# The high pass of the split-precision weight matmul: operands taken from the staged full-precision weights

A Trainium2 kernel in raw Bass, reviewed for correctness before it was run.

## The reference

~~~python
import jax, jax.numpy as jnp
from jax import lax
import numpy as np
D_MODEL = 2048
BATCH = 1
SEQ = 256
DEPTH = 2
N_A_LAYERS = DEPTH // 2
N_B_LAYERS = DEPTH - N_A_LAYERS
GLA_HEADS = 4
GLA_QK_DIM = D_MODEL // 2
GLA_V_DIM = D_MODEL
GLA_DK = GLA_QK_DIM // GLA_HEADS
GLA_DV = GLA_V_DIM // GLA_HEADS
GLA_GATE_RANK = 16
GLA_GATE_TAU = 16.0
GLA_CHUNK = 64
GLA_IN_DIM = 2 * GLA_QK_DIM + 2 * GLA_V_DIM + GLA_GATE_RANK
SB_HEADS = 16
SB_HEAD_DIM = D_MODEL // SB_HEADS
SB_DIM = SB_HEADS * SB_HEAD_DIM
SB_Q_BLOCK = 128
D_FF = 4 * D_MODEL
N_MOD = 6
DEEPNORM_ALPHA = (2.0 * DEPTH) ** 0.25
DEEPNORM_BETA = (8.0 * DEPTH) ** -0.25
LN_EPS = 1e-5
RMS_EPS = 1e-5
kernel_name = "yoco_gla_stickbreaking_deepnorm_adaln"
def layer_norm(x, g, b):
    xf = x.astype(jnp.float32)
    mu = jnp.mean(xf, axis=-1, keepdims=True)
    xc = xf - mu
    var = jnp.mean(xc * xc, axis=-1, keepdims=True)
    return (xc * lax.rsqrt(var + LN_EPS) * g.astype(jnp.float32) + b.astype(jnp.float32)).astype(x.dtype)
def gla_mixer(h, w_in, w_gate_up, b_gate, norm_g, w_out):
    B, T, _ = h.shape
    n_chunks = T // GLA_CHUNK
    proj = h @ w_in
    q, k, v, r, gl = jnp.split(
        proj, [GLA_QK_DIM, 2 * GLA_QK_DIM, 2 * GLA_QK_DIM + GLA_V_DIM, 2 * GLA_QK_DIM + 2 * GLA_V_DIM], axis=-1)
    log_a = jax.nn.log_sigmoid((gl @ w_gate_up + b_gate).astype(jnp.float32)) / GLA_GATE_TAU
    def to_chunks(t, d):
        return t.astype(jnp.float32).reshape(B, n_chunks, GLA_CHUNK, GLA_HEADS, d).transpose(0, 3, 1, 2, 4)
    qc = to_chunks(q, GLA_DK) * (GLA_DK ** -0.5)
    kc = to_chunks(k, GLA_DK)
    vc = to_chunks(v, GLA_DV)
    bc = jnp.cumsum(to_chunks(log_a, GLA_DK), axis=3)
    b_last = bc[:, :, :, -1:, :]
    q_dec = qc * jnp.exp(bc)
    k_intra = kc * jnp.exp(-bc)
    k_state = kc * jnp.exp(b_last - bc)
    chunk_decay = jnp.exp(b_last[:, :, :, 0, :])
    causal = jnp.tril(jnp.ones((GLA_CHUNK, GLA_CHUNK), dtype=jnp.float32))
    scores = jnp.einsum('bhncd,bhnsd->bhncs', q_dec, k_intra) * causal
    o_intra = jnp.einsum('bhncs,bhnse->bhnce', scores, vc)
    def step(state, xs):
        qd, ks, vv, dec = xs
        o = jnp.einsum('bhcd,bhde->bhce', qd, state)
        state = state * dec[..., None] + jnp.einsum('bhcd,bhce->bhde', ks, vv)
        return state, o
    xs = (jnp.moveaxis(q_dec, 2, 0), jnp.moveaxis(k_state, 2, 0),
          jnp.moveaxis(vc, 2, 0), jnp.moveaxis(chunk_decay, 2, 0))
    s0 = jnp.zeros((B, GLA_HEADS, GLA_DK, GLA_DV), jnp.float32)
    _, o_inter = lax.scan(step, s0, xs)
    o = o_intra + jnp.moveaxis(o_inter, 0, 2)
    o = o.transpose(0, 2, 3, 1, 4).reshape(B, T, GLA_HEADS, GLA_DV)
    o = o * lax.rsqrt(jnp.mean(o * o, axis=-1, keepdims=True) + RMS_EPS) * norm_g.astype(jnp.float32)
    o = o.reshape(B, T, GLA_V_DIM) * jax.nn.silu(r.astype(jnp.float32))
    return o.astype(h.dtype) @ w_out
def shared_kv(x, cs, kv_ada_w, kv_ada_b, w_kv):
    B, T, _ = x.shape
    mod = (cs @ kv_ada_w + kv_ada_b)[:, None, :]
    shift, scale = jnp.split(mod, 2, axis=-1)
    kv = (x * (1.0 + scale) + shift) @ w_kv
    k, v = jnp.split(kv, 2, axis=-1)
    return (k.reshape(B, T, SB_HEADS, SB_HEAD_DIM), v.reshape(B, T, SB_HEADS, SB_HEAD_DIM))
def stick_breaking_attention(q, k, v):
    B, T, H, dh = q.shape
    nb = T // SB_Q_BLOCK
    qf = (q.astype(jnp.float32) * (dh ** -0.5)).reshape(B, nb, SB_Q_BLOCK, H, dh).transpose(1, 0, 3, 2, 4)
    kf = k.astype(jnp.float32).transpose(0, 2, 1, 3)
    vf = v.astype(jnp.float32).transpose(0, 2, 1, 3)
    k_pos = jnp.arange(T)
    def block(args):
        qb, start = args
        q_pos = start + jnp.arange(SB_Q_BLOCK)
        mask = k_pos[None, :] < q_pos[:, None]
        z = jnp.einsum('bhqd,bhkd->bhqk', qb, kf)
        log_beta = jax.nn.log_sigmoid(z)
        log_not = jnp.where(mask, log_beta - z, 0.0)
        later = lax.cumsum(log_not, axis=3, reverse=True) - log_not
        a = jnp.where(mask, jnp.exp(log_beta + later), 0.0)
        return jnp.einsum('bhqk,bhkd->bhqd', a, vf)
    starts = jnp.arange(nb) * SB_Q_BLOCK
    o = lax.map(block, (qf, starts))
    return o.transpose(1, 0, 3, 2, 4).reshape(B, T, H * dh).astype(q.dtype)
def sb_mixer(h, k, v, w_q, w_out):
    B, T, _ = h.shape
    q = (h @ w_q).reshape(B, T, SB_HEADS, SB_HEAD_DIM)
    return stick_breaking_attention(q, k, v) @ w_out
def sq_relu_mlp(h, w1, b1, w2, b2):
    u = jax.nn.relu(h @ w1 + b1)
    return (u * u) @ w2 + b2
def setup_inputs(seed: int = 0) -> dict:
    key = jax.random.key(seed)
    ks = jax.random.split(key, 24)
    def nrm(k, shape, std):
        return jax.random.normal(k, shape, jnp.float32) * std
    d = D_MODEL
    gla_col_scale = jnp.concatenate([
        jnp.ones((2 * GLA_QK_DIM,), jnp.float32),
        jnp.full((GLA_V_DIM,), DEEPNORM_BETA, jnp.float32),
        jnp.ones((GLA_V_DIM + GLA_GATE_RANK,), jnp.float32)])
    kv_col_scale = jnp.concatenate([
        jnp.ones((SB_DIM,), jnp.float32), jnp.full((SB_DIM,), DEEPNORM_BETA, jnp.float32)])
    return {
        "x": nrm(ks[0], (BATCH, SEQ, d), 1.0),
        "c": nrm(ks[1], (BATCH, d), 1.0),
        "ada_w": nrm(ks[2], (DEPTH, d, N_MOD * d), 0.1 * d ** -0.5),
        "ada_b": nrm(ks[3], (DEPTH, N_MOD * d), 0.01),
        "ln_g": 1.0 + nrm(ks[4], (DEPTH, 2, d), 0.02),
        "ln_b": nrm(ks[5], (DEPTH, 2, d), 0.02),
        "gla_w_in": nrm(ks[6], (N_A_LAYERS, d, GLA_IN_DIM), d ** -0.5) * gla_col_scale,
        "gla_w_gate_up": nrm(ks[7], (N_A_LAYERS, GLA_GATE_RANK, GLA_QK_DIM), GLA_GATE_RANK ** -0.5),
        "gla_b_gate": nrm(ks[8], (N_A_LAYERS, GLA_QK_DIM), 0.5),
        "gla_norm_g": 1.0 + nrm(ks[9], (N_A_LAYERS, GLA_DV), 0.02),
        "gla_w_out": nrm(ks[10], (N_A_LAYERS, GLA_V_DIM, d), DEEPNORM_BETA * GLA_V_DIM ** -0.5),
        "kv_ada_w": nrm(ks[11], (d, 2 * d), 0.1 * d ** -0.5),
        "kv_ada_b": nrm(ks[12], (2 * d,), 0.01),
        "w_kv": nrm(ks[13], (d, 2 * SB_DIM), d ** -0.5) * kv_col_scale,
        "sb_w_q": nrm(ks[14], (N_B_LAYERS, d, SB_DIM), d ** -0.5),
        "sb_w_out": nrm(ks[15], (N_B_LAYERS, SB_DIM, d), DEEPNORM_BETA * SB_DIM ** -0.5),
        "mlp_w1": nrm(ks[16], (DEPTH, d, D_FF), d ** -0.5),
        "mlp_b1": nrm(ks[17], (DEPTH, D_FF), 0.02),
        "mlp_w2": nrm(ks[18], (DEPTH, D_FF, d), DEEPNORM_BETA * D_FF ** -0.5),
        "mlp_b2": nrm(ks[19], (DEPTH, d), 0.02),
    }
def reference(x, c, ada_w, ada_b, ln_g, ln_b, gla_w_in, gla_w_gate_up, gla_b_gate, gla_norm_g,
              gla_w_out, kv_ada_w, kv_ada_b, w_kv, sb_w_q, sb_w_out, mlp_w1, mlp_b1, mlp_w2, mlp_b2):
    cs = jax.nn.silu(c)
    k_shared = None
    v_shared = None
    for l in range(DEPTH):
        mod = (cs @ ada_w[l] + ada_b[l])[:, None, :]
        sh_a, sc_a, g_a, sh_m, sc_m, g_m = jnp.split(mod, N_MOD, axis=-1)
        h = x * (1.0 + sc_a) + sh_a
        if l < N_A_LAYERS:
            y = gla_mixer(h, gla_w_in[l], gla_w_gate_up[l], gla_b_gate[l], gla_norm_g[l], gla_w_out[l])
        else:
            if k_shared is None:
                k_shared, v_shared = shared_kv(x, cs, kv_ada_w, kv_ada_b, w_kv)
            j = l - N_A_LAYERS
            y = sb_mixer(h, k_shared, v_shared, sb_w_q[j], sb_w_out[j])
        x = layer_norm(DEEPNORM_ALPHA * x + (1.0 + g_a) * y, ln_g[l, 0], ln_b[l, 0])
        h = x * (1.0 + sc_m) + sh_m
        y = sq_relu_mlp(h, mlp_w1[l], mlp_b1[l], mlp_w2[l], mlp_b2[l])
        x = layer_norm(DEEPNORM_ALPHA * x + (1.0 + g_m) * y, ln_g[l, 1], ln_b[l, 1])
    return x
_drawn_inputs = setup_inputs
def setup_inputs(seed=0):
    import zlib
    import numpy as np
    out = dict(_drawn_inputs(seed))
    spreads = {}
    factors = {'ada_b': 4.379,
     'gla_norm_g': 25.36,
     'kv_ada_w': 4.094,
     'kv_ada_b': 25.624,
     'mlp_b1': 4.353,
     'mlp_b2': 2.965}
    for name, (base, spread) in spreads.items():
        noise = np.random.default_rng([zlib.crc32(name.encode()), seed]).standard_normal(out[name].shape)
        drawn = base * np.exp(spread * noise) if base else spread * noise
        out[name] = __import__('jax').numpy.asarray(drawn.astype(out[name].dtype))
    for name, factor in factors.items():
        out[name] = (out[name] * factor).astype(out[name].dtype)
    return out
~~~

## The kernel before

This version passed the check below.

Parts that the change does not touch are left out, as marked.

~~~python
import concourse.bass as bass
import numpy as np
from concourse import mybir
from collections import defaultdict
from contextlib import ExitStack
P = 128
D = 2048
SEQ = 256
TOK = SEQ // P
KT = D // P
FF = 4 * D
RANK = 16
TAU = 16.0
CHUNK = 64
NCH = SEQ // CHUNK
GLA_H = 4
GLA_DK = D // 2 // GLA_H
GLA_DV = D // GLA_H
GJ = D // 2 // P
SB_H = 16
DH = D // SB_H
ALPHA = 4.0 ** 0.25
EPS = 1e-5
TW = 1024
SW = 512
ST = 8
BODY = 16
RING = 4
# ... lines 29 to 36 left out
N_TILES = _at
MODS = ["lead", "lead", "g_a0", "sh_m0", "sc_m0", "g_m0", "sh_k", "sc_k", "sh_a1", "sc_a1",
        "g_a1", "sh_m1", "sc_m1", "g_m1"]
MOD = {n: KT * i for i, n in enumerate(MODS)}
N_MODT = KT * len(MODS)
LEAD, LEAD_BUFS = 2 * KT, 8
LEAD_MODS = 4
LEAD_TILES = 3
MOD_AT = {8: tuple(range(1, 16, 2)), 6: (1, 4, 6, 9, 12, 14), 4: (1, 5, 9, 13), 2: (6, 14), 0: ()}
SCHEDULE = [("gv", 0, 4, 8), ("go", 0, 2, 6), ("u0", 0, 8, 6), ("d0", 0, 4, 6), ("d0", 64, 1, 2), ("d0", 80, 3, 6),
            ("aq", 0, 4, 6), ("av", 0, 2, 2), ("ao", 0, 2, 4), ("u1", 0, 4, 4), ("u1", 64, 12, 0)]
HALF_BODY, HALF_BODY_MODS = 8, 4
PLAN = {T0["gq1"]: (LEAD, HALF_BODY_MODS)}
# ... lines 50 to 57 left out
N_GLA_TURNED = 4
H_GLA, H_GLAO, H_M0, H_Q, H_KV, H_M1 = range(6)
PAIRS = KT // 2
Z_AT = [T0["ak"] + 15 + 6 * p for p in range(SB_H // 2)]
HEAD_AT = [T0["av"] + 8 * (p // 2) + 12 + p % 2 for p in range(SB_H // 2)]
HEAD_SPLIT_AT = [T0["av"] + 28 + p for p in range(4)] + [T0["ao"] + i for i in (1, 2, 9, 10)]
O_AT = [T0["gr"] + i for i in (3, 5, 8, 10)]
SILU_AT = [T0["gr"] + i for i in (16, 19, 27, 35)]
GLAO_AT = [T0["gr"] + i for i in (24, 25, 26, 27, 31)] + [T0["go"] + i for i in (0, 7, 8)]
LAST_PARTS = [(0, (0, 1)), (1, (0,)), (1, (1,))]
WARM = 20
PRE = 2
def build_kernel(nc, tiles, mods, c_t, x_rows, mod_b, ln_t, b1_t, bg_t, w_gl, wgu, normg_t, ln_rows, b2_rows, out):
    F32, F32R, BF16 = mybir.dt.float32, mybir.dt.float32r, mybir.dt.bfloat16
    ACT, ALU = mybir.ActivationFunctionType, mybir.AluOpType
    ctx = ExitStack()
    with ctx:
        def sb(name, shape, dt=F32):
            return ctx.enter_context(nc.sbuf_tensor(name, shape, dt))
        def sem(name):
            return ctx.enter_context(nc.semaphore(name))
        raw = sb("raw", [P, RING, TW])
        w_hi = sb("w_hi", [P, RING, TW], F32R)
        w_lo = sb("w_lo", [P, RING, TW], F32R)
        mod_w = sb("mod_w", [P, 2, D])
        cs = sb("cs", [P, D])
        X = sb("X", [P, TOK, D])
        h_hi = sb("h_hi", [P, KT, SEQ], F32R)
        h_lo = sb("h_lo", [P, KT, SEQ], F32R)
        R = sb("R", [P, 8 * D])
        G = sb("G", [P, D])
        S = sb("S", [P, D])
# ... lines 90 to 110 left out
        ps = ctx.enter_context(nc.psum_tensor("ps", [P, 8, 512], F32))
# ... lines 112 to 114 left out
        KK = [R[:, kk_at[n]:kk_at[n + 1]].rearrange("p (j t) -> p j t", j=GJ) for n in range(NCH)]
        bc_f, tmp_f = R[:, 4 * D:5 * D], R[:, 5 * D:6 * D]
        reset_f, wgu_f = R[:, 3 * D:4 * D], R[0:RANK, 2 * D:2 * D + D // 2]
        SC = R[:, kk_at[NCH]:kk_at[NCH] + D].rearrange("p (h s t) -> p h s t", h=GLA_H, s=TOK)
# ... lines 119 to 129 left out
        ZW = SEQ + P
# ... lines 131 to 163 left out
        g_rows = nc.dram_tensor("g_rows", (4, KT, P), F32, kind="Internal").ap()
# ... lines 165 to 169 left out
        HALF_AT = {2 * i: i for i in range(HALF_BODY_MODS)}
        def mod_positions(per_body):
            return {j: i for i, j in enumerate(MOD_AT[per_body])}
        CONSTS, SETUP = 11, 80
        GATE_BANK = [4, 2, 4, 2]
        HALF_END = [[T0[n] + k * (h + 1) for h in range(2)] for n, k in (("go", 16), ("d0", 64), ("ao", 16), ("d1", 64))]
        LN_LOADS = [32, 64, 96, 128]
        @block.sync
        def _(sp):
            sp.dma_start(c_col[:, 0, :], c_t).then_inc(c_loaded, 16)
            sp.dma_start(mod_bt[:], mod_b).then_inc(mod_b_loaded, 16)
            def load_tile(t, slot, first=False):
                if not first:
                    sp.wait_ge(lo_ready, t - RING + 1)
                sp.dma_start(raw[:, slot, :], tiles[bass.ds(t, 1), :, :].rearrange("a p n -> p (a n)"))\
                  .then_inc(raw_loaded[slot], 16)
            def load_mod(a, slot, first=False):
                if not first:
                    sp.wait_ge(mod_done, a - 1)
                sp.dma_start(mod_w[:, slot, :], mods[bass.ds(a, 1), :, :].rearrange("a p n -> p (a n)"))\
                  .then_inc(mod_loaded[slot], 16)
            def body(t, a, per_body, at=None, n=BODY):
                at = at or mod_positions(per_body)
# ... lines 193 to 224 left out
        def _(pool):
# ... lines 226 to 228 left out
            nc.gpsimd.affine_select(out=ident[:], in_=ident[:], compare_op=ALU.not_equal, fill=1.0, base=0,
                                    pattern=[[-1, P]], channel_multiplier=1).then_inc(diag_made, 1)
            for dst, src in ((lnt, ln_t), (b1t, b1_t), (bgt, bg_t), (normg, normg_t)):
                pool.dma_start(dst[:], src).then_inc(setup_loaded, 16)
            pool.dma_start(wgu_f, wgu).then_inc(setup_loaded, 16)
            nc.gpsimd.memset(keep_sum[:], 1.0).then_inc(consts_made, 1)
# ... lines 235 to 278 left out
        def _(act):
            steps = [0]
            def link(ins):
                steps[0] += 1
                ins.then_inc(act_step, 1)
                act.wait_ge(act_step, steps[0])
            def split_tile(t, slot, lap, first=False):
                act.wait_ge(raw_loaded[slot], 16 * lap)
                if not first:
                    act.wait_ge(tile_used, t - RING + 1)
                nc.scalar.activation(w_hi[:, slot, :], raw[:, slot, :], ACT.Copy).then_inc(hi_ready, 1)
            H = defaultdict(list)
            def body(t, hooks=None, lap0=None, skip=0, n=BODY):
# ... lines 292 to 298 left out
            def loop(t_first, n, make_hooks):
                with act.Fori(0, n) as b:
                    body(t_first + BODY * b, make_hooks(b), t_first // RING + (BODY // RING) * b)
            def rows_out(done, par, dst, s=None):
                def f():
                    act.wait_ge(tile_used, done)
                    if s is not None:
                        act.wait_ge(blocks_turned, s)
                    nc.scalar.activation(dst, ps[:, 2 * par:2 * par + 2, :], ACT.Copy).then_inc(rows_copied, 1)
                return f
            def staged():
                return rows_buf.rearrange("p (a n) -> p a n", a=TOK)
            def relu(s, i, layer, first=False):
                def f():
                    act.wait_ge(blocks_turned, s + 1)
# ... lines 314 to 320 left out
                return f
            def keep_turned(s, dst, scale=1.0):
                def f():
                    act.wait_ge(blocks_turned, s + 1)
                    nc.scalar.activation(dst, ps[:, 6:8, :].rearrange("p a n -> p (a n)"), ACT.Copy, scale=scale)\
                      .then_inc(turned_act, 1)
                return f
            def h_full_pair(occ, pr, co=None):
# ... lines 329 to 332 left out
                for i in range(2):
                    kt = 2 * pr + i
                    dst, src = full[:, i * SEQ:(i + 1) * SEQ], ps[:, h_bank(occ, pr), i * SEQ:(i + 1) * SEQ]
                    if occ == H_GLAO:
                        g = kt % (GLA_DV // P)
                        ins = nc.scalar.activation(dst, src, ACT.Identity, scale=normg[:, g:g + 1])
                    else:
                        ins = nc.scalar.activation(dst, src, ACT.Identity, scale=co[:, 0, kt:kt + 1], bias=co[:, 1, kt:kt + 1])
                ins.then_inc(h_full, 1)
            def h_split_pair(occ, pr, used=None):
# ... lines 343 to 345 left out
                full = turned_buf[:, (pr % 2) * 512:(pr % 2 + 1) * 512]
                nc.scalar.activation(h_hi[:, 2 * pr:2 * pr + 2, :], full.rearrange("p (a t) -> p a t", a=2), ACT.Copy)\
                  .then_inc(h_hi_ready, 1)
            def h_pair(occ, pr, co=None, used=None):
# ... lines 350 to 367 left out
            def norm_scale(occ, t=None):
                for tok in range(TOK):
# ... lines 370 to 373 left out
                    nc.scalar.activation(rstd[:, tok:tok + 1], rstd[:, tok:tok + 1], ACT.Exp, scale=-0.5).then_inc(rstd_ready, 1)
            def ln_of_exp(dst, src, done):
                link(nc.scalar.activation(dst, src, ACT.Abs))
                link(nc.scalar.activation(dst, dst, ACT.Exp, scale=-1.0))
                nc.scalar.activation(dst, dst, ACT.Ln, bias=1.0).then_inc(done, 1)
            nc.scalar.preload_act_table_set("natural_log_exp_and_others")
            act.wait_ge(c_loaded, 16)
# ... lines 381 to 391 left out
            for pr in range(PAIRS):
                act.wait_ge(lead_coef, pr + 1)
                for kt in (2 * pr, 2 * pr + 1):
                    ins = nc.scalar.activation(xT[:, kt, :], xT[:, kt, :], ACT.Identity, scale=coef[:, 0, kt:kt + 1], bias=coef[:, 1, kt:kt + 1])
                ins.then_inc(h_full, 1)
                act.wait_ge(h_full, pr + 1)
                nc.scalar.activation(h_hi[:, 2 * pr:2 * pr + 2, :], xT[:, 2 * pr:2 * pr + 2, :], ACT.Copy).then_inc(h_hi_ready, 1)
                for i in range(LEAD_TILES):
                    t = LEAD_TILES * pr + i
# ... lines 401 to 421 left out
            def decays3():
                act.wait_ge(bc_ready, 2)
                nc.scalar.activation(flat(gEks), tmp_f, ACT.Exp, scale=1.0 / TAU).then_inc(decay_ready, 1)
            def v_out(i, dst, t):
                return rows_out(t + ST * (i + 1), i % 2, dst[:, :, i * SW:(i + 1) * SW])
            def scores_out():
                act.wait_ge(scores_done, 1)
                act.wait_ge(sc_cleared, 1)
                nc.scalar.activation(SC[:, :, 0, P:SEQ], ps[:, 4:8, P:SEQ], ACT.Copy).then_inc(scores_copied, 1)
            K, V, RR, O = T0["gq1"], T0["gv"], T0["gr"], T0["go"]
            rows3 = lambda v: v.rearrange("p (a n) -> p a n", a=TOK)
            for j, (bank, dst) in enumerate(((2, gla_rows[1]), (0, gla_rows[0]), (4, gla_rows[2]))):
                def f(j=j, bank=bank, dst=dst):
                    act.wait_ge(tile_used, K - LEAD_TILES + j + 1)
                    nc.scalar.activation(rows3(dst), ps[:, bank:bank + 2, :], ACT.Copy).then_inc(rows_copied, 1)
                H[K + j].append(f)
            for at, f in ((4, gate_log), (5, gate_log2), (6, gate_log3), (9, decays1), (10, decays2), (12, decays3)):
# ... lines 439 to 484 left out
            def mlp(layer):
                up, down, s = T0[f"u{layer}"], T0[f"d{layer}"], TURNED0[f"u{layer}"]
                def hooks(b, first=False):
                    i, t = 2 * b, up + BODY * b
                    late = {10: [rows_out(t + 8, 0, staged(), s + i)], 14: [relu(s + i, i, layer, first)]}
# ... lines 490 to 495 left out
                loop(up + BODY, 7, lambda b: hooks(b + 1))
                def split_src(kt, slot, m, made):
                    def f():
                        act.wait_ge(tile_used, m)
                        act.wait_ge(squared, 16 * layer + made)
                        nc.scalar.activation(h_hi[:, slot:slot + 2, :], R[:, bass.ds(kt * SEQ, 2 * SEQ)].rearrange("p (a t) -> p a t", a=2),
                                             ACT.Copy).then_inc(src_hi, 1)
                    return f
# ... lines 504 to 516 left out
            Q, K, V, O = T0["aq"], T0["ak"], T0["av"], T0["ao"]
            h_start(H_Q, 3, Q, coef2)
            for i in range(8):
                t = Q + 8 * i
                dst, scale = (qT, DH ** -0.5) if i < 4 else (kT, 1.0)
                H[t + 10].append(rows_out(t + 8, i % 2, staged(), TURNED0["aq"] + i))
                H[t + 14].append(keep_turned(TURNED0["aq"] + i, dst[:, 4 * (i % 4):4 * (i % 4) + 4, :].rearrange("p h t -> p (h t)"), scale))
            H[Q + 21].append(gate_row_out(2))
            for pr in range(PAIRS):
# ... lines 526 to 549 left out
            def o_split(p):
                def f():
                    act.wait_ge(head_kept, p + 1)
                    act.wait_ge(tile_used, V + 24 + p + 1)
                    nc.scalar.activation(h_hi[:, 2 * p:2 * p + 2, :], qT[:, 2 * p:2 * p + 2, :], ACT.Copy).then_inc(head_hi, 1)
                return f
            for p in range(SB_H // 2):
# ... lines 557 to 566 left out
        def _(dve):
            steps = [0]
            def link(ins):
                steps[0] += 1
                ins.then_inc(dve_step, 1)
                dve.wait_ge(dve_step, steps[0])
            def split_tile(t, slot, first=False):
                dve.wait_ge(hi_ready, t + 1)
                if not first:
                    dve.wait_ge(tile_used, t - RING + 1)
                nc.vector.tensor_tensor(w_lo[:, slot, :], raw[:, slot, :], w_hi[:, slot, :].bitcast(F32), ALU.subtract)\
                  .then_inc(lo_ready, 1)
            def mod_tile(a, buf, loaded, lap):
# ... lines 580 to 582 left out
            H = defaultdict(list)
# ... lines 584 to 608 left out
            def h_pair(occ, pr):
                dve.wait_ge(h_hi_ready, PAIRS * occ + pr + 1)
                full = turned_buf[:, (pr % 2) * 512:(pr % 2 + 1) * 512]
                nc.vector.tensor_tensor(h_lo[:, 2 * pr:2 * pr + 2, :], full.rearrange("p (a t) -> p a t", a=2),
                                        h_hi[:, 2 * pr:2 * pr + 2, :].bitcast(F32), ALU.subtract).then_inc(h_lo_ready, 1)
            def h_start(occ, t):
                for pr in range(2, PAIRS):
# ... lines 616 to 675 left out
            def update_hooks(l, t):
                pieces = [update_piece(l, q, m) for q in range(4) for m in (True, False)]
                for j, f in enumerate(pieces):
                    H[t + j].append(f)
# ... lines 680 to 692 left out
            def lead_h(pr):
                dve.wait_ge(h_hi_ready, pr + 1)
                nc.vector.tensor_tensor(h_lo[:, 2 * pr:2 * pr + 2, :], xT[:, 2 * pr:2 * pr + 2, :],
                                        h_hi[:, 2 * pr:2 * pr + 2, :].bitcast(F32), ALU.subtract).then_inc(h_lo_ready, 1)
            def lead_tile(t):
                split_tile(t, t % RING, first=t < RING)
# ... lines 699 to 762 left out
                                            incl[0:CHUNK, 0:CHUNK].unsqueeze(1).to_broadcast([CHUNK, GLA_H, CHUNK]), ALU.mult)
                    ins = nc.vector.tensor_tensor(SC[:, :, st, st * P + CHUNK:(st + 1) * P], ps[:, 4:8, hi],
                                                  incl[:, CHUNK:P].unsqueeze(1).to_broadcast([P, GLA_H, CHUNK]), ALU.mult)
                ins.then_inc(scores_masked, 1)
            K, V, RR, O = T0["gq1"], T0["gv"], T0["gr"], T0["go"]
            for at, f in ((3, gate_logits), (7, log_sigmoid), (8, running_sums), (10, sums_to_end), (15, gla_keys(0)),
                          (19, gla_keys(1)), (20, gla_decayed), (23, gla_queries(0)), (27, gla_queries(1)),
                          (32, scores_masked_out)):
                H[K + at].append(f)
            def o_gate(i):
                def f():
                    o = gO[:, :, i * SW:(i + 1) * SW]
                    dve.wait_ge(r_taken, i + 1)
                    dve.wait_ge(o_copied, i + 1)
                    nc.vector.tensor_tensor(o, o, rows_buf.rearrange("p (a n) -> p a n", a=TOK), ALU.mult).then_inc(o_ready, 1)
                return f
            for i in range(4):
                H[SILU_AT[i] + 2].append(o_gate(i))
            H[RR + 5].append(lambda: gate_column(0, "g_a0"))
            for pr in range(PAIRS):
                H[GLAO_AT[pr] + 4].append(lambda pr=pr: h_pair(H_GLAO, pr))
            for j, f in half0(0, ALPHA).items():
                H[O + 16 + j] += f
            body(K, LEAD, 0, None, {j: H.get(K + j, []) for j in range(HALF_BODY)}, at=HALF_AT, n=HALF_BODY)
            for i in range(6):
                run(V + BODY * i)
            make_coef(coef, "sc_m0", "sh_m0", 0)
            normalise(0, ALPHA, T0["u0"], H_M0)
            def mlp(layer):
                up, down, s, l = T0[f"u{layer}"], T0[f"d{layer}"], TURNED0[f"u{layer}"], 2 * layer
                def square(i):
                    def f():
                        dve.wait_ge(turned_act, s - N_GLA_TURNED + i + 1)
                        nc.vector.tensor_tensor(R[:, bass.ds(i * TW, TW)], turned_buf, turned_buf, ALU.mult).then_inc(squared, 1)
                    return f
                def hooks(b):
                    return {15: [square(2 * b)], 7: [square(2 * b - 1)]}
                h_start(H_M0 if layer == 0 else H_M1, up)
                update_hooks(l, up + 7)
                H[up + 15].append(square(0))
                run(up, skip=PRE)
                if layer == 0:
                    loop(up + BODY, 7, lambda b: hooks(b + 1))
                else:
                    loop(up + BODY, 3, lambda b: hooks(b + 1))
                    loop(up + 4 * BODY, 4, lambda b: hooks(b + 4))
                def split_src(kt, slot, m, made):
                    def f():
                        dve.wait_ge(src_hi, m)
                        dve.wait_ge(squared, 16 * layer + made)
                        nc.vector.tensor_tensor(h_lo[:, slot:slot + 2, :], R[:, bass.ds(kt * SEQ, 2 * SEQ)].rearrange("p (a t) -> p a t", a=2),
                                                h_hi[:, slot:slot + 2, :].bitcast(F32), ALU.subtract).then_inc(src_lo, 1)
                    return f
                def bias_rows():
                    dve.wait_ge(g_loaded, 16 * (2 + 2 * layer))
                    dve.wait_ge(b2_loaded, 16 * (layer + 1))
                    dve.wait_ge(x_updated, l + 1)
                    link(nc.vector.tensor_tensor(S[:], S[:], G[:], ALU.mult))
                def add_bias(tok):
                    return lambda: link(nc.vector.scalar_tensor_tensor(X[:, tok, :], X[:, tok, :], ALPHA, S[:], ALU.mult, ALU.add))
                for half in range(2):
                    t = down + 64 * half
                    m = 64 * layer + 32 * half
                    def src_hooks(b, m=m, made=16):
                        return {j: [split_src(16 * b + j, j, m + 8 * b + j // 2 + 1, made)] for j in range(0, BODY, 2)}
                    if half == 0:
                        extra = {7: [square(15)], 8: [lambda: gate_column(1 + 2 * layer, f"g_m{layer}")]}
                    else:
                        extra = merge({1: [bias_rows], 3: [add_bias(0)], 5: [add_bias(1)]}, half0(1 + 2 * layer, 1.0))
                    run(t, merge(src_hooks(0, made=4), extra))
                    loop(t + BODY, 3, lambda b: src_hooks(b + 1))
            mlp(0)
            make_coef(coef, "sc_k", "sh_k", 1)
            make_coef(coef2, "sc_a1", "sh_a1", 1)
            normalise(1, 1.0, T0["aq"], H_Q)
            Q, K, V, O = T0["aq"], T0["ak"], T0["av"], T0["ao"]
            h_start(H_Q, Q)
            H[Q + 17].append(lambda: gate_column(2, "g_a1"))
            for pr in range(PAIRS):
                H[Q + 28 + pr].append(lambda pr=pr: h_pair(H_KV, pr))
            update_hooks(1, K + 5)
            def z_part(p):
                def f():
                    z, w1, w2 = ps[:, 4:6, 0:ZW], wk[p % 2][0], wk[p % 2][1]
                    dve.wait_ge(z_ln, p + 1)
                    if p >= 2:
                        dve.wait_ge(a_turned, p - 1)
                    nc.vector.scalar_tensor_tensor(w2, z, 0.0, w1, ALU.max, ALU.add).then_inc(sp_ready, 1)
                    dve.wait_ge(sp_ready, p + 1)
                    sums, terms = (w.rearrange("p h c -> p (h c)")[:, ::-1] for w in (w1, w2))
                    link(nc.vector.tensor_tensor_scan(sums, keep_sum[:, ::-1], terms, 0.0, ALU.mult, ALU.add))
                return f
            def a_part(p):
                def f():
                    w1, w2 = wk[p % 2]
                    nc.vector.tensor_tensor(w2, ps[:, 4:6, 0:ZW], w1, ALU.subtract).then_inc(logit_ready, 1)
                return f
            def o_split(p):
                def f():
                    dve.wait_ge(head_hi, p + 1)
                    nc.vector.tensor_tensor(h_lo[:, 2 * p:2 * p + 2, :], qT[:, 2 * p:2 * p + 2, :],
                                            h_hi[:, 2 * p:2 * p + 2, :].bitcast(F32), ALU.subtract).then_inc(head_lo, 1)
                return f
            for p in range(SB_H // 2):
                H[Z_AT[p] + 4].append(z_part(p))
                H[Z_AT[p] + 5].append(a_part(p))
                H[HEAD_SPLIT_AT[p] + 1].append(o_split(p))
            for j, f in half0(2, ALPHA).items():
                H[O + 16 + j] += f
            run(Q, skip=PRE)
            for i in range(1, 8):
                run(Q + BODY * i)
            make_coef(coef, "sc_m1", "sh_m1", 2)
            normalise(2, ALPHA, T0["u1"], H_M1)
            mlp(1)
            last_parts(3, 1.0)
            dve.wait_ge(ln_loaded, LN_LOADS[3])
            for half in range(2):
                cols = slice(half * TW, (half + 1) * TW)
                for tok in range(TOK):
                    x = X[:, tok, cols]
                    dve.wait_ge(var_ready, 6 + tok + 1)
                    link(nc.vector.scalar_tensor_tensor(x, x, mv[:, tok, 0:1], Bg[3][:, cols], ALU.subtract, ALU.mult))
                    dve.wait_ge(rstd_ready, 6 + tok + 1)
                    nc.vector.scalar_tensor_tensor(x, x, rstd[:, tok:tok + 1], Bb[3][:, cols], ALU.mult, ALU.add).then_inc(x_updated, 1)
        @block.tensor
        def _(pe):
            mm = nc.tensor.matmul
            def times_hi(dst, kt, tok, slot, c, start, more=False):
                toks = slice(tok * P, (tok + 1) * P)
                mm(dst, h_hi[:, kt, toks], w_hi[:, slot, c], start=start, stop=False, skip_group_check=more)
                return mm(dst, h_lo[:, kt, toks], w_hi[:, slot, c], start=False, stop=False, skip_group_check=more)
            def times_lo(dst, kt, tok, slot, c, stop, more=False):
                return mm(dst, h_hi[:, kt, tok * P:(tok + 1) * P], w_lo[:, slot, c], start=False, stop=stop, skip_group_check=more)
            def stripe_tile(t, j, par, inputs=None, slot=None, bank=None):
                pe.wait_ge(hi_ready, t + 1)
                if inputs is not None:
                    pe.wait_ge(h_lo_ready, inputs)
                slot = j % RING if slot is None else slot
                bank = 2 * par if bank is None else bank
                parts = [(2 * (j % ST) + i, tok, slice(i * SW, (i + 1) * SW)) for i in range(2) for tok in range(TOK)]
                for kt, tok, c in parts:
                    times_hi(ps[:, bank + tok, :], kt, tok, slot, c, kt == 0, more=True)
                pe.wait_ge(lo_ready, t + 1)
                for kt, tok, c in parts:
                    last = times_lo(ps[:, bank + tok, :], kt, tok, slot, c, kt == KT - 1, more=True)
                last.then_inc(tile_used, 1)
            H = defaultdict(list)
            def stripes(t, u, occ=None, hooks=None):
                for j in range(BODY):
                    if j % ST == 0:
                        pe.wait_ge(rows_copied, u + j // ST - 1)
                    stripe_tile(t + j, j, j // ST, None if occ is None or j >= ST else PAIRS * occ + j + 1)
                    for f in (H.get(t + j, ()) if hooks is None else hooks.get(j, ())):
                        f()
            def turn(u, s, freed, rows=rows_buf):
                def f():
                    pe.wait_ge(rows_copied, u + 1)
                    for sm, v in freed:
                        pe.wait_ge(sm, v)
                    for blk in range(4):
                        for tok in range(TOK):
                            o = (blk % 2) * SEQ + tok * P
                            last = nc.tensor.transpose(ps[:, 6 + blk // 2, o:o + P],
                                                       rows[:, tok * SW + blk * P:tok * SW + (blk + 1) * P], ident[:])
                    last.then_inc(blocks_turned, 1)
                return f
            def turn_pair(occ, pr, src, bufs=4):
                if occ == H_GLA and pr >= bufs:
                    pe.wait_ge(xt_copied, pr - bufs + 1)
                elif pr >= bufs:
                    pe.wait_ge(h_full, PAIRS * occ + pr - bufs + 1)
                for i in range(2):
                    kt = 2 * pr + i
                    for tok in range(TOK):
                        last = nc.tensor.transpose(ps[:, h_bank(occ, pr), i * SEQ + tok * P:i * SEQ + (tok + 1) * P],
                                                   src[:, tok, kt * P:(kt + 1) * P], ident[:])
                last.then_inc(h_turned, 1)
            def turn_normed(occ, pr, l):
                def f():
                    pe.wait_ge(xn_ready, 4 * l + pr // 2 + 1)
                    turn_pair(occ, pr, X)
                return f
            def turn_first(occ, l):
                for pr in range(PAIRS // 2):
                    turn_normed(occ, pr, l)()
                return [turn_normed(occ, PAIRS // 2 + j, l) for j in range(PAIRS // 2)]
            def gate_turn(occ):
                def f():
                    pe.wait_ge(g_made, occ + 1)
                    if occ == 0:
                        pe.wait_ge(o_copied, 3)
                    nc.tensor.transpose(ps[0:KT, GATE_BANK[occ], 0:P], g_col[:], ident[:]).then_inc(g_turned, 1)
                return f
            HALF_BANKS = {0: (0, 4), 1: (2, 6)}
            def wide(t, half, first, src, hooks=None, last=False):
                def tile(j, toks, ns=(0, 1)):
                    parts = [(HALF_BANKS[half][tok] + n, tok, slice(n * SW, (n + 1) * SW)) for tok in toks for n in ns]
                    pe.wait_ge(hi_ready, t + j + 1)
                    pe.wait_ge(*src(j))
                    for bank, tok, c in parts:
                        times_hi(ps[:, bank, :], j, tok, j % RING, c, first and j == 0, more=True)
                    pe.wait_ge(lo_ready, t + j + 1)
                    for bank, tok, c in parts:
                        ins = times_lo(ps[:, bank, :], j, tok, j % RING, c, first and j == BODY - 1, more=True)
                    return ins
                for j in range(BODY - RING if last else BODY):
                    tile(j, range(TOK)).then_inc(tile_used, 1)
                    for f in (H.get(t + j, ()) if hooks is None else hooks.get(j, ())):
                        f()
                if last:
                    for part, (tok, ns) in enumerate(LAST_PARTS):
                        for j in range(BODY - RING, BODY):
                            ins = tile(j, [tok], ns)
                            if part == len(LAST_PARTS) - 1:
                                ins.then_inc(tile_used, 1)
                        if part < len(LAST_PARTS) - 1:
                            ins.then_inc(part_done, 1)
                    for i in range(WARM):
                        nc.tensor.transpose(ps[:, 5, (i % 4) * P:(i % 4 + 1) * P], ident[:], ident[:])
            pe.wait_ge(c_diag, 1)
            for n in range(4):
                last = mm(ps[:, n, :], ones[:], S[:, n * SW:(n + 1) * SW], start=True, stop=True)
            last.then_inc(c_spread, 1)
            pe.wait_ge(x_loaded, 16)
            pe.wait_ge(consts_made, CONSTS)
            for pr in range(PAIRS):
                turn_pair(H_GLA, pr, X)
            pe.wait_ge(xt_copied, PAIRS)
            pe.wait_ge(gl_loaded, 16)
            for pr in range(PAIRS):
                pe.wait_ge(h_lo_ready, pr + 1)
                for kt in (2 * pr, 2 * pr + 1):
                    c = slice(kt * RANK, (kt + 1) * RANK)
                    last = mm(ps[0:RANK, 6, 0:SEQ], gl_w[:, c], xT[:, kt, :], start=kt == 0, stop=kt == KT - 1)
                if pr == PAIRS - 1:
                    last.then_inc(gl_done, 1)
                for i, bank in enumerate((2, 0, 4)):
                    t = LEAD_TILES * pr + i
                    stripe_tile(t, pr, None, slot=t % RING, bank=bank)
            def gates():
                pe.wait_ge(gl_copied, 1)
                pe.wait_ge(setup_loaded, SETUP)
                pe.wait_ge(rows_copied, 3)
                for j in range(GJ):
                    last = mm(ps[:, 4 + j // 2, (j % 2) * SEQ:(j % 2 + 1) * SEQ], wgu_f[:, j * P:(j + 1) * P], glT, start=True, stop=True)
                last.then_inc(gate_done, 1)
            def scores():
                pe.wait_ge(turned_dve, 4)
                for h in range(GLA_H):
                    for n in range(NCH):
                        for st in range(n // 2 + 1):
                            m = min(P, CHUNK * (n + 1) - st * P)
                            for j in (2 * h, 2 * h + 1):
                                last = mm(ps[0:m, 4 + h, st * SEQ + n * CHUNK:st * SEQ + (n + 1) * CHUNK],
                                          KK[n][:, j, st * P:st * P + m], gqd[:, j, n * CHUNK:(n + 1) * CHUNK],
                                          start=j % 2 == 0, stop=j % 2 == 1)
                last.then_inc(scores_done, 1)
            def o_head(h):
                def f():
                    if h == 0:
# ... lines 1024 to 1028 left out
                    for tok in range(TOK):
                        for st in range(tok + 1):
                            last = mm(ps[:, o_bank(h, tok), :], SC[:, h, st, tok * P:(tok + 1) * P],
                                      gV[:, st, h * GLA_DV:(h + 1) * GLA_DV], start=st == 0, stop=st == tok)
                    last.then_inc(o_done, 1)
# ... lines 1034 to 1039 left out
            K, V, RR, O = T0["gq1"], T0["gv"], T0["gr"], T0["go"]
# ... lines 1041 to 1073 left out
            def mlp(layer):
                up, down, u, s = T0[f"u{layer}"], T0[f"d{layer}"], STRIPE0[f"u{layer}"], TURNED0[f"u{layer}"]
                occ = H_M0 if layer == 0 else H_M1
                rest = turn_first(occ, 2 * layer)
                def freed(s, first=False):
                    return [] if first and layer == 0 else [(turned_act, s - N_GLA_TURNED)]
                def hooks(b, first=False):
                    i = 2 * b
                    late = {11: [turn(u + i, s + i, freed(s + i, first))]}
# ... lines 1083 to 1086 left out
                for half in range(2):
# ... lines 1088 to 1097 left out
                    with pe.Fori(1, 4 - half) as b:
                        wide(t + BODY * b, half, False, src(b), {})
                    if half == 1:
                        wide(t + 3 * BODY, half, False, src(3), {}, last=True)
            mlp(0)
            Q, K, V, O = T0["aq"], T0["ak"], T0["av"], T0["ao"]
# ... lines 1104 to 1117 left out
            def z_part(p):
                def f():
# ... lines 1120 to 1122 left out
                    for i in range(2):
                        h, bank = 2 * p + i, ps[:, 4 + i, :]
                        mm(bank[:, 0:P], qT[:, h, 0:P], kT[:, h, 0:P], start=True, stop=False)
                        mm(bank[:, 0:P], ident_bf[:], mask_bf[:], start=False, stop=True)
                        mm(bank[:, P:ZW], qT[:, h, P:SEQ], kT[:, h, :], start=True, stop=False)
                        last = mm(bank[:, SEQ:ZW], ident_bf[:], mask_bf[:], start=False, stop=True)
                    last.then_inc(z_done, 1)
                return f
# ... lines 1131 to 1139 left out
            def head_part(p):
                def f():
# ... lines 1142 to 1146 left out
                    for i in range(2):
                        h = 2 * p + i
                        c = slice(h * DH, (h + 1) * DH)
                        mm(ps[:, 6 + p % 2, i * SEQ:(i + 1) * SEQ], aV[:, 0, c], qT[:, h, :], start=True, stop=False)
                        last = mm(ps[:, 6 + p % 2, i * SEQ + P:(i + 1) * SEQ], aV[:, 1, c], kT[:, h, 0:P], start=False, stop=True)
                    last.then_inc(head_done, 1)
                return f
# ... lines 1154 to 1208 left out
def kernel(**inputs):
    import concourse.bacc as _bacc
    from concourse.bass_utils import run_bass_kernel_spmd as _run
    nc = _bacc.Bacc("TRN2", target_bir_lowering=False, num_devices=1)
    arrays, args = {}, []
    for name, a in _layout(**{k: np.asarray(v) for k, v in inputs.items()}).items():
        a = np.ascontiguousarray(a)
        arrays[f"in_{name}"] = a
        args.append(nc.dram_tensor(f"in_{name}", a.shape, mybir.dt.from_np(a.dtype), kind="ExternalInput").ap())
    args.append(nc.dram_tensor("out", (SEQ, D), mybir.dt.float32, kind="ExternalOutput").ap())
# ... lines 1219 to 1222 left out
~~~

## The change

Each weight tile is loaded into `raw`, split into `w_hi` and `w_lo`, and multiplied in three passes to recover close to fp32 accuracy. The change makes the leading product in `times_hi` a plain fp32 matmul. It views `h_hi` as F32 and streams the unsplit weights from `raw`, so the dominant term no longer depends on the rounding of `w_hi`. The passes with `h_lo` and `w_lo` still accumulate into the same PSUM bank.

~~~diff
--- before.py
+++ after.py
@@ -889,9 +889,9 @@
         def _(pe):
             mm = nc.tensor.matmul
             def times_hi(dst, kt, tok, slot, c, start, more=False):
                 toks = slice(tok * P, (tok + 1) * P)
-                mm(dst, h_hi[:, kt, toks], w_hi[:, slot, c], start=start, stop=False, skip_group_check=more)
+                mm(dst, h_hi[:, kt, toks].bitcast(F32), raw[:, slot, c], start=start, stop=False, skip_group_check=more)
                 return mm(dst, h_lo[:, kt, toks], w_hi[:, slot, c], start=False, stop=False, skip_group_check=more)
             def times_lo(dst, kt, tok, slot, c, stop, more=False):
                 return mm(dst, h_hi[:, kt, tok * P:(tok + 1) * P], w_lo[:, slot, c], start=False, stop=stop, skip_group_check=more)
             def stripe_tile(t, j, par, inputs=None, slot=None, bank=None):
~~~

## The check

The check is the build for the chip, then a run in the instruction-level simulator with its race detector on. The run must end, and the outputs must be finite and agree with the reference within bounds. The ways it can end:

A. it passes
B. a data race: two accesses to the same memory (SBUF, PSUM or DRAM) that nothing orders, a PSUM bank conflict among them
C. a semaphore race: a wait that different increments can meet, or an increment or clear that is not ordered with a wait and can change what the wait sees
D. deadlock or hang: instructions wait on each other for ever, whether the build finds the cycle, the simulator stops, or the run times out
E. NaN or inf turns up in an output or on the way
F. wrong values: finite, but they differ from the reference by more than the check allows
G. a read of memory that was never written or still holds another tile's data, or an access out of bounds
H. the build refuses the kernel: no space, an operand or instruction that the hardware rules do not allow, or a check of the builder such as low-precision accumulation
I. the chip stops the program with an error

## The review, before the run

**What changed in the data flow.** `raw` was a private staging ring. SP wrote it, ACT read it to make `w_hi`, and DVE read it to make `w_lo`. PE is now a third reader, through `raw[:, slot, c]` in `times_hi`, for every tile of `stripe_tile` and `wide`.

**RAW order on `raw`: safe.** PE waits `hi_ready, t + 1`. ACT increments that after `act.wait_ge(raw_loaded[slot], 16 * lap)` and after its own read. The load of tile t is therefore ordered before PE's read.

**WAR order on `raw`: the least trusted place.** The slot is refilled by `load_tile`, whose only gate is `sp.wait_ge(lo_ready, t - RING + 1)`. For tile 4 into slot 0 this is `lo_ready >= 1`.

- That increment comes from DVE's `split_tile(0)`, after `raw - w_hi`. DVE waits for `hi_ready`, so ACT's read is covered, and DVE's own read is covered by completion.
- PE's read of tile 0 is covered by nothing. PE reports its reads through `last.then_inc(tile_used, 1)`, and SP does not wait on `tile_used` here.
- No indirect path exists. To raise `lo_ready` to t + 1, DVE waits `tile_used, t - RING + 1`, which speaks for tile t-4 and not tile t.
- PE waits on `lo_ready` only after the `times_hi` loop, which orders PE after DVE and not SP after PE.

The old code was correct with this gate. `w_hi` and `w_lo`, the buffers PE used to read, are protected by `act.wait_ge(tile_used, t - RING + 1)` and the matching DVE wait. Those waits do not protect `raw`.

**With numbers.** Suppose PE is in tile 8, so `tile_used = 8`. ACT and DVE may split tiles up to 11, because tile 11 needs `tile_used >= 8`. That gives `lo_ready = 12`. SP may then load tiles 12 to 15 into all four `raw` slots while PE still has to read tiles 8 to 11 from them. The DMA write and the matmul read are unordered, and when PE lags it can also read the wrong tile's weights. The pattern repeats for every refilled slot and starts in the lead section. The Trainium skill's big-picture architecture page says engines run in parallel and synchronise only through semaphores, so program order on other queues gives no help.

**End of the kernel.** In the `last=True` tail, the final four tiles are read several times over `LAST_PARTS`. No load follows them, so that part is safe.

**Numerics, a second fault.** `raw = w_hi + w_lo`, so the first pass already contains `h_hi * w_lo`. `times_lo` then adds `h_hi * w_lo` again. The sum is the intended product plus one surplus `h_hi * w_lo`. That is a small error of the size the split was built to remove. Whether it exceeds the bounds cannot be told from the code. Wrong tiles from the race would be much larger.

**Build legality: looks safe.** Both operands of the new matmul are F32, and `gl_w` with `xT` in the lead section appears to be an existing plain fp32 matmul. `h_hi[...].bitcast(F32)` is already used on DVE. The output stays 512 fp32 columns in one bank. `skip_group_check=True` is still passed.

**Shapes and slots: safe.** `raw` and `w_hi` are both `[P, RING, TW]`, and ACT copies slot to slot, so PE's slot index and column slice name the same tile.

**PSUM: safe.** Banks, `start` and `stop` flags and the evacuation waits are unchanged. The first product still carries `start`.

**Semaphores and deadlock: safe.** No wait or increment was added, removed or moved. A slower PE pass only delays `tile_used`.

**Uninitialised reads: safe.** Every `raw` slot is loaded before `hi_ready` permits a read.

Chances: A 3%, B 88%, C 1%, D 1%, E 1%, F 4%, G 0%, H 2%, I 0%.

Forecast: B

## The result

The version failed with a data race.

~~~text
RaceCondition: Single-core race (core 0)
WRITE(raw) without proper synchronization with prior op READ(raw) which is PE instruction #41, but this WRITE is only synchronized with PE instructions through #36. The current op is SDMA packets on HWDGE queue of SP (qSPDynamicHW) engines 0,1,2,3,4,5,6,7,8,9,10,11,12,13,14,15 (#16 on engine 0).
Prior Instruction I-8722 :  PE Matmult out=[dt.float32@ps_set+1536:[[4096, 128], [1, 512]]] in=[dt.float32@raw_set:[[4096, 128], [1, 512]], dt.float32@h_hi_set+128:[[4096, 128], [1, 128]]] start_tensor_calc=True stop_tensor_calc=False tile_size=(128, 128) tile_position=(0, 0) 
Current Instruction I-70 :  SP DMACopy wait:S[lo_ready]>=1 out=[dt.float32@raw_set:[[4096, 128], [1, 1024]]] in=[dt.float32@in_tiles_set+524288:[[1024, 128], [1, 1024]]] queue=qSPDynamicHW mode=Copy oob_is_err=True cce_op=AluOpType.bypass single_packet=False ant_dge_precooked=True  update:S[raw_loaded0]+=16
~~~

## Why

The fault is that `times_hi` now streams `raw[:, slot, c]`, while the gate on refilling `raw` still speaks for DVE and, through `hi_ready`, for ACT, but not for PE. In `load_tile`, SP waits `sp.wait_ge(lo_ready, t - RING + 1)` and then issues the DMA into `raw[:, slot, :]`. Before the change, ACT and DVE were the only readers of `raw` in the split. DVE's `lo_ready` increment came after its own read and after ACT's, because `split_tile` on DVE first waits `hi_ready, t + 1`. PE reports that it has finished with a tile through `tile_used`, and SP does not wait on that there.

The message decodes exactly.

- **The write.** Its source offset is 524288. One tile is 128 × 1024 = 131072 elements, so this is tile 4. It updates `raw_loaded0`, so it fills slot 0. Its wait is `lo_ready >= 1`, which is 4 - RING + 1.
- **The read.** It takes `raw` at offset 0, which is slot 0, columns 0 to 511. It takes `h_hi` at offset 128, which is kt 0, tok 1. It writes `ps` at 1536, which is bank 3, or `bank + tok` with bank 2. This is the second leading product of tile 0 in the lead section.
- **The numbers.** Counted from 1, PE issues 4 matmuls for `c_spread` and 8 × 4 = 32 transposes, which makes 36. Two `gl_w` matmuls are #37 and #38. Tile 0 opens with the product for tok 0 (#39), its `h_lo` partner (#40) and the product for tok 1 (#41).

So `lo_ready >= 1` orders the DMA after the transposes, through #36, and after none of PE's work on tile 0. PE waits on `lo_ready` only after its leading products. That orders PE behind DVE and does nothing to hold SP behind PE.

The gap repeats whenever a slot is refilled. ACT and DVE may run up to a ring ahead of PE, since they wait `tile_used, t - RING + 1` for a tile t. That wait guards `w_hi` and `w_lo`, not `raw`.

No repair is shown. The minus line of the diff, reading `w_hi`, is the only remedy with a run behind it: that version passed. To keep the new operand, one candidate is `sp.wait_ge(tile_used, t - RING + 1)` in `load_tile`, beside the existing wait (not run). For tile 4 it waits until tile 0's last matmul is done. `tile_used` is raised on the last `times_lo` of a tile, after all its reads of `raw`, so for every refill that goes through `load_tile` this would order the DMA after PE's reads and not merely quiet the checker. It also gives up prefetch distance, because a slot stays occupied until PE is finished with it.

The `.bitcast(F32)` on `h_hi` has nothing to do with the race.

The evidence leaves several things open. Much of SP's program is left out, so whether other loads queued behind the later wait could close a cycle is not settled. Nor does the message say why #41 is named rather than #39, which reads the same bytes. The run stopped before any output comparison. The full-precision pass already contains `h_hi * w_lo`, and `times_lo` adds it again; whether that surplus would break the bounds is unknown.

## On a chip

It could do harm on a chip: the DMA can overwrite a slot while PE is still streaming the old tile, giving finite but wrong products with no error. This rests on the code, which has no wait between the two, and on the Trainium skill's architecture page, which says engines run in parallel and synchronise only through semaphores; whether the timing would actually hit it is not shown.

## The review in hindsight

The review named both the cause and the letter. The deciding step was to list PE as "a third reader" of `raw` and then ask which semaphore speaks for it: "PE's read of tile 0 is covered by nothing." Its worked case, tile 4 into slot 0 with `lo_ready >= 1`, is the very pair in the message.

One line was too broad: it fits the tail of `mlp(1)`, which ends the kernel, but not that of `mlp(0)`. On the `last=True` tail it said "No load follows them, so that part is safe." As printed, that call sits in `mlp(layer)` under `if half == 1` with no condition on the layer, and `mlp(0)` is followed by the `aq` section, whose tiles must be loaded. In layer 0 the last four tiles are each read in three parts, with `tile_used` raised only in the last part. `lo_ready` can cover all four well before that, so the exposure there is wider than elsewhere. The forecast did not depend on it.

## What to carry to other kernels

When a change points an engine at a buffer it did not read before, find the wait that releases that buffer for refilling and check that it counts the new reader's completion. A release semaphore raised by one consumer does not speak for another that reads the same tile, unless the first has waited for the other's read to complete, as DVE did here for ACT through `hi_ready`. In a staged pipeline, check each stage's ring separately: here the guard on the split copies did not extend to the source they were made from.
